# A change to a kernel

A Trainium2 kernel in raw Bass for eight cores. Each change is traced through the code before it is run; then its result is given, and at the end why.

## The inputs

From the reference program:

~~~python
D_MODEL = 1024
BATCH = 4
SEQ = 8192
DEPTH = 1
DEC_BATCH = 8
DEC_SEQ = 32
PAST_LEN = 4096
CHUNK = 64
D_MIX = D_MODEL
M_HEADS = 4
M_DIM = (D_MIX // 2) // M_HEADS
A_HEADS = 8
A_KV_HEADS = 2
A_GROUP = A_HEADS // A_KV_HEADS
A_DIM = (D_MIX // 2) // A_HEADS
WINDOW = 128
WIN_CHUNKS = WINDOW // CHUNK
D_FF = 4 * D_MODEL
EPS = 1e-6
M_W = M_HEADS * M_DIM
A_QW = A_HEADS * A_DIM
A_KW = A_KV_HEADS * A_DIM
SPLITS = (M_W, M_W, M_W, M_W, M_HEADS, M_HEADS, A_QW, A_KW, A_KW)
N_IN = sum(SPLITS)
def setup_inputs(seed: int = 0) -> dict:
    key = jax.random.key(seed)
    ks = jax.random.split(key, 24)
    f32 = jnp.float32
    wb = min(WINDOW, PAST_LEN)
    def nrm(k, shape, scale):
        return jax.random.normal(k, shape, f32) * scale
    b_i = nrm(ks[13], (DEPTH, M_HEADS), 0.1)
    b_f = jnp.linspace(3.0, 6.0, M_HEADS, dtype=f32)[None, :] + nrm(ks[14], (DEPTH, M_HEADS), 0.1)
    return {
        'x_prompt': nrm(ks[0], (BATCH, SEQ, D_MODEL), 1.0),
        'x_sample': nrm(ks[1], (DEC_BATCH, DEC_SEQ, D_MODEL), 1.0),
        'c_prompt': nrm(ks[2], (BATCH, D_MODEL), 1.0),
        'c_sample': nrm(ks[3], (DEC_BATCH, D_MODEL), 1.0),
        'cache_swa_k': nrm(ks[4], (DEPTH, DEC_BATCH, wb, A_KV_HEADS, A_DIM), 1.0),
        'cache_swa_v': nrm(ks[5], (DEPTH, DEC_BATCH, wb, A_KV_HEADS, A_DIM), 1.0),
        'state_mlstm_C': nrm(ks[6], (DEPTH, DEC_BATCH, M_HEADS, M_DIM, M_DIM), 0.1),
        'state_mlstm_n': nrm(ks[7], (DEPTH, DEC_BATCH, M_HEADS, M_DIM), 0.1),
        'state_mlstm_m': nrm(ks[8], (DEPTH, DEC_BATCH, M_HEADS), 1.0),
        'w_ada': nrm(ks[9], (DEPTH, D_MODEL, 6 * D_MODEL), 0.5 * D_MODEL ** -0.5),
        'b_ada': nrm(ks[10], (DEPTH, 6 * D_MODEL), 0.02),
        'g_norm1': 1.0 + nrm(ks[11], (DEPTH, D_MODEL), 0.02),
        'w_in': nrm(ks[12], (DEPTH, D_MODEL, N_IN), D_MODEL ** -0.5),
        'b_gates': jnp.concatenate([b_i, b_f], axis=-1),
        'g_q': 1.0 + nrm(ks[15], (DEPTH, A_DIM), 0.02),
        'g_k': 1.0 + nrm(ks[16], (DEPTH, A_DIM), 0.02),
        'sinks': nrm(ks[17], (DEPTH, A_HEADS), 0.5),
        'g_mlstm_out': 1.0 + nrm(ks[18], (DEPTH, M_HEADS, M_DIM), 0.02),
        'w_out': nrm(ks[19], (DEPTH, D_MIX, D_MODEL), D_MIX ** -0.5),
        'g_norm2': 1.0 + nrm(ks[20], (DEPTH, D_MODEL), 0.02),
        'w_up': nrm(ks[21], (DEPTH, D_MODEL, D_FF), D_MODEL ** -0.5),
        'w_down': nrm(ks[22], (DEPTH, D_FF, D_MODEL), D_FF ** -0.5),
    }
~~~

## The kernel

This version passes the check below. Parts that the changes do not touch are left out, as marked.

~~~python
import numpy as np
from contextlib import ExitStack
import concourse.bass as bass
import concourse.mybir as mybir
from concourse.bass_utils import run_bass_kernel_spmd
F32 = mybir.dt.float32
BF16 = mybir.dt.bfloat16
AF = mybir.ActivationFunctionType
ALU = mybir.AluOpType
AX = mybir.AxisListType
D = 1024
KC = 8
DFF = 4096
TS = 32
N_CORES = 8
EPS = 1e-6
TINY = 1e-36
KSCALE = float(128.0 ** -0.5)
# ... lines 19 to 24 stand in the diff
    NPT, NMT = NP // 512, NM // 512
    NBLK = 4 * NMT
    def din(name, shape, dt=F32):
        return nc.dram_tensor(name, list(shape), dt, kind="ExternalInput").ap()
# ... lines 29 to 45 stand in the diff
    onp_d = dout("onp", [128, 4]); omp_d = dout("omp", [4, 1])
# ... lines 47 to 50 left out
    with es:
        sems = {}
        def S(name):
            if name not in sems:
                sems[name] = es.enter_context(nc.semaphore(name))
            return sems[name]
        def sb(name, shape, dt):
# ... lines 58 to 74 stand in the diff
        xrs = sb("xrs", [128, KC, TS], F32)
# ... lines 76 to 80 left out
        hTp = [uT[:, 8 * i:8 * i + 8, :] for i in range(2)]
# ... lines 82 to 87 left out
        sqf = sb("sq", [128, KC * 128], F32)
        sq = sqf[:, :].rearrange("p (c t) -> p c t", t=128)
# ... lines 90 to 105 left out
        gz = sb("gz", [128, 4, 8], F32); lf = sb("lf", [128, 4, 4], F32)
        A12 = sb("A12", [128, 32], F32); G = sb("G", [128, 20], F32)
# ... lines 108 to 119 stand in the diff
        prev = lambda k: 4 if k == 0 else (k - 1) % 3
        ni = lambda k: k
        hTk = lambda k: hT[k % 2][:, :, 0:Tk(k)]
        tile_of = lambda k: (k - 1) // 4
        place = {}
# ... lines 125 to 133 left out
        def x1v(k):
            return xrs[:, :, :] if k == 0 else xb[k % 2][:, :, :]
# ... lines 136 to 167 left out
        def tensor_program(e):
# ... lines 169 to 200 left out
            def mod(j):
                e.wait_ge(S("ld_wa%d" % (j % 4)), 16 * (j // 4 + 1))
                pb = ring(("mod", j), "d_mod", j + 1)
                for q in range(4):
                    for kc in range(KC):
                        i = e.matmul(pb[:, q * 2:q * 2 + 2], lhsT=wa[j % 4][:, kc, q * 128:(q + 1) * 128], rhs=siluT[:, kc, :], start=(kc == 0), stop=(kc == KC - 1))
                i.then_inc(S("p_mod"), 1)
            def n1(i_, T):
                e.wait_ge(S("d_r1"), i_ + 1)
                pb = ring(("n1", i_), "a_rs1", 2 * i_ + 1)
                e.matmul(pb[:, 0:T], lhsT=ones_f[:, :], rhs=rs1[:, 0:T], start=True, stop=True).then_inc(S("p_n1"), 1)
            def n2(k):
                T = Tk(k)
                e.wait_ge(S("d_r2"), k + 1)
                pb = ring(("n2", k), "a_rs2", 2 * k + 1)
                e.matmul(pb[:, 0:T], lhsT=ones_f[:, :], rhs=rs2[:, 0:T], start=True, stop=True).then_inc(S("p_n2"), 1)
            def n1p(t):
                e.wait_ge(S("d_rp"), 4 * t + 4)
                e.matmul(ring(("n1p", t), "a_rsp", 2 * t + 1), lhsT=ones_f[:, :], rhs=rsp[t % 2], start=True, stop=True).then_inc(S("p_np"), 1)
            def pz(t):
                e.wait_ge(S("a_hgp"), t + 1)
# ... lines 222 to 230 stand in the diff
                e.wait_ge(S("d_vp"), 4 * t + 4)
                e.wait_ge(S("a_kp4"), 4 * t + 4)
                pp = ring2(("stp", t), "d_chp", 2 * t + 3)
                for h in range(4):
                    for b in range(4):
                        i = e.matmul(pp[:, h // 2, (h % 2) * 129:(h % 2 + 1) * 129], lhsT=Kp4[b][:, h * 128:(h + 1) * 128], rhs=vx4[b][:, h, :], start=(b == 0), stop=(b == 3))
                i.then_inc(S("p_stp"), 1)
# ... lines 238 to 247 stand in the diff
            def pgates_b(t):
                e.wait_ge(S("d_gtp"), 11 * t + 3)
                pp = pairs[place[("gtp", t)]]
# ... lines 251 to 253 left out
            def pgates_c(t):
                e.wait_ge(S("d_gtp"), 11 * t + 8)
                pp = pairs[place[("gtp", t)]]
                e.matmul(pp[:, 0, 256:264], lhsT=ones_f[0:4, :], rhs=RH[:, :], start=True, stop=True).then_inc(S("p_mbp"), 1)
            def aq(k):
                e.wait_ge(S("d_hg"), k + 1)
                tokmm(ring(("aq", k), "d_qn", k + 1), hTk(k), C_AQ, 512, Tk(k)).then_inc(S("p_aq"), 1)
            def qk(k, c0, key, rel, sem):
                T = Tk(k)
                pb = ring((key, k), rel, k + 1)
# ... lines 264 to 267 left out
            def vv(k):
                tokmm(ring(("v", k), "d_v", k + 1), hTk(k), C_V, 512, Tk(k)).then_inc(S("p_v"), 1)
            def oo(k):
                tokmm(ring(("o", k), "a_sg", 3 * k + 1), hTk(k), C_O, 512, Tk(k)).then_inc(S("p_o"), 1)
            def akvg(k):
                e.wait_ge(S("d_hg"), k + 1)
                rel = ("d_kn", 1 if k == 0 else 2) if k in (0, NBLK) else ("a_akv", 3 * (k + 1) + 3)
                tokmm(ring(("akv", k), rel[0], rel[1]), hTk(k), C_AK, 264, Tk(k)).then_inc(S("p_akv"), 1)
# ... lines 276 to 284 left out
            def gates_a(k):
                T = Tk(k)
                e.wait_ge(S("a_g"), 2 * k + 2)
                pb = ring(("gt", k), "d_gt", 10 * k + 10)
                e.matmul(pb[0:T, 0:4], lhsT=maskT[0:T, 0:T], rhs=lf[0:T, 0, :], start=True, stop=True)
                e.matmul(pb[0:4, 4:5], lhsT=lf[0:T, 0, :], rhs=ones_f[0:T, 0:1], start=True, stop=True).then_inc(S("p_nf"), 1)
            def gates_b(k):
                T = Tk(k)
                e.wait_ge(S("d_gt"), 10 * k + 3)
                e.transpose(out=bank(place[("gt", k)])[0:4, 128:128 + T], in_=A12[0:T, 0:4], identity=ident_f[0:T, 0:T]).then_inc(S("p_at"), 1)
            def gates_c(k):
                e.wait_ge(S("d_gt"), 10 * k + 8)
                e.matmul(bank(place[("gt", k)])[:, 256:264], lhsT=ones_f[0:4, :], rhs=RH[:, :], start=True, stop=True).then_inc(S("p_mb"), 1)
# ... lines 298 to 361 left out
            def mt(k):
# ... lines 363 to 366 left out
                for cc in range(KC):
                    src = qn if cc < 4 else mixB
                    i = e.transpose(out=pt[:, cc * 128:cc * 128 + T], in_=src[0:T, (cc % 4) * 128:(cc % 4 + 1) * 128], identity=ident_b[0:T, 0:T])
                i.then_inc(S("p_mt"), 1)
# ... lines 371 to 378 stand in the diff
                    for kc in range(KC):
                        i = e.matmul(pb[:, cc * 128:cc * 128 + T], lhsT=wout[:, kc, c * 128:(c + 1) * 128], rhs=mixT[:, kc, 0:T], start=(kc == 0), stop=(kc == KC - 1))
                i.then_inc(S("p_wo"), 1)
            pos = {}
            def ffn(k, x):
                u, groups = ffn_upto(k, x, pos)
                for kind, s in groups:
                    if kind == "up":
# ... lines 387 to 391 left out
                        pb = fring(("up", u, s), "a_re", 32 * u + s + 1)
# ... lines 393 to 395 left out
                    elif kind == "ups":
                        if s == 0:
                            e.wait_ge(S("d_h2s"), 1)
                        pb = fring(("ups", s), "a_us", s + 1)
# ... lines 400 to 403 left out
                    elif kind == "dn":
                        c, g = divmod(s, 4)
                        q = 16 * u + 8 + c
                        if g == 0:
                            e.wait_ge(S("ld_fs%d" % (q % 2)), 16 * (q // 2 + 1))
                            pb = fring(("dn", u, c), "d_y", 8 * u + c + 1)
                        if c == 0:
                            e.wait_ge(S("d_sq"), 32 * u + 8 * g + 8)
                        pb = bank(place[("dn", u, c)])
# ... lines 413 to 417 left out
                    else:
                        if s == 0:
                            e.wait_ge(S("d_us"), 8)
                        pb = fring(("dns", s), "d_ys", s + 1)
                        w = fs[s % 2].rearrange("p a b -> p (a b)").rearrange("p (j n) -> p j n", n=128)
                        for j in range(32):
                            i = e.matmul(pb[:, 0:TS], lhsT=w[:, j, :], rhs=uTs[:, j, :], start=(j == 0), stop=(j == 31))
# ... lines 425 to 436 stand in the diff
                if t > 0:
                    pstate(t - 1)
                for b in range(4):
# ... lines 440 to 445 stand in the diff
                        pgates_b(t)
                for b in range(4):
# ... lines 448 to 464 stand in the diff
                main = k <= NBLK
# ... lines 466 to 485 left out
                if main:
# ... lines 487 to 502 left out
                    num(k)
# ... lines 504 to 526 stand in the diff
                    ffn(k, 15)
                    gates_c(k + 1)
                ffn(k, 16)
        def scalar_program(e):
            last = {"sq": None}
# ... lines 532 to 536 left out
            def sq_free():
                if last["sq"] is not None:
                    e.wait_ge(S(last["sq"][0]), last["sq"][1])
            def sq1(i_, x, T):
                sq_free()
                act(sqf[:, 0:8 * T].rearrange("p (t c) -> p c t", c=KC), x, AF.Square, "a_sq1")
                last["sq"] = ("d_r1", i_ + 1)
# ... lines 544 to 595 left out
            def akv(k, pkey, sem, n, sl, T):
                e.wait_ge(S(sem), n)
                p = bank(place[pkey])
                act(vsw[sl][0:T, :, 0:64], p[0:T, 128:256].rearrange("p (k d) -> p k d", d=64), AF.Copy, "a_akv")
                e.wait_ge(S("p_kt"), k + 2)
                act(knb[0:T, :, :, :], p[0:T, 0:128].rearrange("p (k d) -> p k d", d=64).unsqueeze(2).to_broadcast([T, 2, 2, 64]), AF.Copy, "a_akv")
                act(knf[0:T, :], p[0:T, 0:128], AF.Square, "a_akv")
            def krs(k, sl, T):
                e.wait_ge(S("d_kr"), k + 2)
                act(rks[0:T, sl, :], rks[0:T, sl, :], AF.Ln, "a_krs", scale=1.0 / 64, bias=EPS)
                e.wait_ge(S("a_krs"), 2 * k + 3)
                act(rks[0:T, sl, :], rks[0:T, sl, :], AF.Exp, "a_krs", scale=-0.5)
            def kts(j, sl, T):
                e.wait_ge(S("p_kt"), j + 1)
                src = bank(place[("kt", j)]).bitcast(BF16)[:, 0:256].rearrange("p (k t) -> p k t", t=128)[:, :, 0:T]
                if j == 0:
                    act(kTs[sl][:, :, 0:T], src, AF.Copy, "a_kts")
                else:
                    act(kTs[sl][:, :, 0:T], src, AF.Identity, "a_kts", scale=gkp[:, 0:1])
            def gates_ln(k):
                T = Tk(k)
                e.wait_ge(S("d_gt"), 10 * k + 1)
                act(lf[0:T, 0, :], gz[0:T, 0, 4:8], AF.Exp, "a_g", scale=-1.0)
                e.wait_ge(S("a_g"), 2 * k + 1)
                act(lf[0:T, 0, :], lf[0:T, 0, :], AF.Ln, "a_g", bias=1.0)
            def gates_e(k):
                T = Tk(k)
                e.wait_ge(S("d_gt"), 10 * k + 10)
                act(E[k % 2][:, 0:12], G[:, 0:12], AF.Exp, "a_E")
# ... lines 625 to 674 left out
            def ssq(k):
# ... lines 676 to 678 left out
                pp = pairs[place[("num", k)]][0:T, :, 0:258].rearrange("p b (h v) -> p b h v", v=129)[:, :, :, 0:128]
# ... lines 680 to 688 left out
            def ffn(k, x):
                u, groups = ffn_upto(k, x, pos)
                for kind, s in groups:
# ... lines 692 to 697 left out
                    elif kind == "ups":
                        e.wait_ge(S("p_us"), s + 1)
                        act(uTs[:, 4 * s:4 * s + 4, :], bank(place[("ups", s)])[:, 0:4 * TS].rearrange("p (m t) -> p m t", t=TS), AF.Relu, "a_us")
# ... lines 701 to 710 stand in the diff
                pre_sq(1, b)
            for t in range(NPT):
                nxt, nxt2 = t + 1 < NPT, t + 2 < NPT
                if nxt:
                    pre_rs(t + 1)
                pre_g(t)
# ... lines 717 to 724 stand in the diff
                        pre_pass(t + 1, 2 * b, 2 * b + 2)
# ... lines 726 to 747 stand in the diff
                if main:
# ... lines 749 to 760 left out
                if k + 2 <= NBLK:
                    e.wait_ge(S("ld_xb%d" % (k % 2)), 16 * ((k + 2 + 1) // 2))
# ... lines 763 to 787 left out
                    fac(k)
# ... lines 789 to 796 stand in the diff
                ffn(k, 13)
                if k < NBLK:
                    krs(k + 1, slot(k + 1), 128)
                    kts(k + 3, slot(k + 1), 128)
                ffn(k, 14)
# ... lines 802 to 809 stand in the diff
                i = e.tensor_tensor(out=out, in0=a, in1=b, op=op)
                if sem is not None:
                    i.then_inc(S(sem), 1)
            def ts(out, a, s1, op, sem=None, s2=None, op1=None):
                i = e.tensor_scalar(out=out, in0=a, scalar1=s1, scalar2=s2, op0=op) if op1 is None else e.tensor_scalar(out=out, in0=a, scalar1=s1, scalar2=s2, op0=op, op1=op1)
                if sem is not None:
                    i.then_inc(S(sem), 1)
            def stt(out, a, s, b, op0, op1, sem=None):
                i = e.scalar_tensor_tensor(out=out, in0=a, scalar=s, in1=b, op0=op0, op1=op1)
                if sem is not None:
                    i.then_inc(S(sem), 1)
            def cp(out, a, sem=None):
                i = e.tensor_copy(out=out, in_=a)
                if sem is not None:
                    i.then_inc(S(sem), 1)
            def red(out, a, op, sem):
                e.tensor_reduce(out=out, in_=a, axis=AX.X, op=op).then_inc(S(sem), 1)
            def r1(i_, T):
                e.wait_ge(S("a_sq1"), i_ + 1)
                if i_ > 0:
                    e.wait_ge(S("d_h1"), i_)
                red(rs1[:, 0:T], sqf[:, 0:8 * T].rearrange("p (t c) -> p t c", c=KC), ALU.add, "d_r1")
            def h1(i_, x, dst, T):
                e.wait_ge(S("a_rs1"), 2 * i_ + 2)
                tt(dst, x, rs1[:, 0:T].unsqueeze(1).to_broadcast([128, KC, T]), ALU.mult, "d_h1")
# ... lines 835 to 842 left out
            def pre_r(t, b):
                e.wait_ge(S("a_sqp"), 4 * t + b + 1)
                if b == 0 and t >= 2:
                    e.wait_ge(S("d_hp"), 4 * t - 4)
                red(rsp[t % 2][:, b * 128:(b + 1) * 128], sqp[b % 2].rearrange("p (t c) -> p t c", c=KC), ALU.add, "d_rp")
            def pre_h(t, b):
                if b == 0:
                    e.wait_ge(S("a_rsp"), 2 * t + 2)
                    if t >= 2:
                        e.wait_ge(S("p_vp"), 4 * t - 4)
                tt(hTp[t % 2][:, :, b * 128:(b + 1) * 128], px(t, b), rsp[t % 2][:, b * 128:(b + 1) * 128].unsqueeze(1).to_broadcast([128, KC, 128]), ALU.mult, "d_hp")
# ... lines 854 to 901 left out
            def gates_z(k):
                T = Tk(k)
                e.wait_ge(S("p_akv"), k + 1)
                tt(gz[0:T, 0, :], bank(place[("akv", k)])[0:T, 256:264], bgb[0:T, :], ALU.add, "d_gt")
# ... lines 906 to 916 left out
            def gates_nf(k):
                T = Tk(k)
                e.wait_ge(S("p_nf"), k + 1)
                g = bank(place[("gt", k)])
                cp(A12[0:T, 4:8], g[0:T, 0:4], "d_gt")
                e.wait_ge(S("d_gt"), 10 * k + 2)
                tt(A12[0:T, 0:4], gz[0:T, 0, 0:4], A12[0:T, 4:8], ALU.add, "d_gt")
# ... lines 924 to 992 left out
            def den(k):
# ... lines 994 to 1005 left out
                e.wait_ge(S("d_ssr"), k + 1)
                stt(st2[0:T, 12:16], st2[0:T, 8:12], 128.0 * EPS, st2[0:T, 0:4], ALU.mult, ALU.add, "d_den")
            def mix(k):
# ... lines 1009 to 1011 left out
                pp = pairs[place[("num", k)]]
# ... lines 1013 to 1026 left out
            def x2(k, half):
                T = Tk(k)
# ... lines 1029 to 1044 stand in the diff
                if k > 0:
                    e.wait_ge(S("d_h2"), k)
# ... lines 1047 to 1066 left out
            def ffn(k, x):
                u, groups = ffn_upto(k, x, pos)
                for kind, s in groups:
# ... lines 1070 to 1075 left out
                    elif kind == "dn" and s % 4 == 3:
# ... lines 1077 to 1080 left out
                        if c == 0:
                            e.wait_ge(S("d_x2"), 2 * (4 * u + 4) + 2)
                        xv = xr[u % 2][:, c, :]
# ... lines 1084 to 1087 left out
            e.wait_ge(S("ld_c"), 16 * NCONST)
# ... lines 1089 to 1095 left out
            e.memset(mu[:], 0.0).then_inc(S("d_chp"), 1)
            e.wait_ge(S("a_sil"), 1)
            ts(sil_t[:], sil_t[:], 1.0, ALU.add, "d_sil")
            e.wait_ge(S("d_sil"), 1)
# ... lines 1100 to 1114 stand in the diff
            gammas(0, gn1T, 8)
            for b in range(4):
                pre_r(1, b)
            for t in range(NPT):
                nxt, nxt2 = t + 1 < NPT, t + 2 < NPT
                pre_z(t)
# ... lines 1121 to 1140 stand in the diff
                if nxt2:
                    pre_r(t + 2, 3)
# ... lines 1143 to 1168 stand in the diff
                end = 1 <= k <= NBLK + 1
# ... lines 1170 to 1212 left out
                if k == 0:
# ... lines 1214 to 1216 left out
                    cp(nvec[:], ChatS[:, :, 128], "d_nv")
# ... lines 1218 to 1228 stand in the diff
                    hg(k + 2)
                if k < NBLK:
                    kr(k + 1, 128, slot(k + 1))
# ... lines 1232 to 1250 stand in the diff
                ffn(k, 15)
# ... lines 1252 to 1256 left out
                if k == NBLK:
                    e.wait_ge(S("st_outs"), 48)
                    e.wait_ge(S("d_chat"), NBLK + 1)
                    cp(nvec[:], Chat[:, :, 128], "d_nv")
        def gpsimd_program(e):
            def load_wa(j):
                if j >= 4:
                    e.wait_ge(S("p_mod"), j - 3)
                e.dma_start(out=wa[j % 4][:], in_=wada_d[j]).then_inc(S("ld_wa%d" % (j % 4)), 16)
# ... lines 1266 to 1280 stand in the diff
                e.dma_start(out=wdn_s[i], in_=wdn_d[i]).then_inc(S(scr_sem(8 + i)), 16)
            e.dma_start(out=oks_d[0:128 - TS, :], in_=ck_d[TS:128, :]).then_inc(S("cc_out"), 16)
            e.dma_start(out=ovs_d[0:128 - TS, :], in_=cv_d[TS:128, :]).then_inc(S("cc_out"), 16)
            e.wait_ge(S("d_kn"), 1)
            e.dma_start(out=oks_d[128 - TS:128, :], in_=knS).then_inc(S("kv_outs"), 16)
            e.dma_start(out=ovs_d[128 - TS:128, :], in_=vfS).then_inc(S("kv_outs"), 16)
            e.wait_ge(S("d_chat"), 1)
            e.dma_start(out=oCs_d.rearrange("h d v -> d h v"), in_=ChatS[:, :, 0:128]).then_inc(S("st_outs"), 16)
            e.dma_start(out=oms_d, in_=muS[:]).then_inc(S("st_outs"), 16)
            e.wait_ge(S("d_nv"), 1)
            e.dma_start(out=ons_d, in_=nvec[:]).then_inc(S("st_outs"), 16)
            for u in range(NMT):
                if u == NMT - 1:
# ... lines 1294 to 1298 left out
                    e.dma_start(out=omp_d, in_=mu[:]).then_inc(S("st_outp"), 16)
                    e.dma_start(out=onp_d, in_=nvec[:]).then_inc(S("st_outp"), 16)
                for c in range(KC):
                    e.wait_ge(S("d_y"), 8 * u + c + 1)
                    e.dma_start(out=ym_d[u, c], in_=xr[u % 2][:, c, :]).then_inc(S("st_ya" if c < 4 else "st_yb"), 16)
# ... lines 1304 to 1306 left out
                if u + 2 < NMT:
                    e.wait_ge(S("st_ya"), 64 * (u + 1))
                    e.dma_start(out=xr[u % 2][:, 0:4, :], in_=xm_d[u + 2, :, 0:4, :]).then_inc(S("ld_xm%d" % (u % 2)), 16)
                    e.wait_ge(S("st_yb"), 64 * (u + 1))
                    e.dma_start(out=xr[u % 2][:, 4:8, :], in_=xm_d[u + 2, :, 4:8, :]).then_inc(S("ld_xm%d" % (u % 2)), 16)
# ... lines 1312 to 1316 left out
            e.wait_ge(S("kv_outp"), 32)
# ... lines 1318 to 1338 stand in the diff
                    e.wait_ge(S("p_mod"), 12)
# ... lines 1340 to 1343 left out
                if q >= 2:
                    nm, v = slab_free(q - 2)
# ... lines 1346 to 1357 stand in the diff
                e.dma_start(out=xr[t][:, 4:8, :], in_=xm_d[t, :, 4:8, :]).then_inc(S("ld_xr%d" % t), 16)
# ... lines 1359 to 1365 left out
        with nc.Block() as block:
            @block.tensor
            def _(e):
                tensor_program(e)
            @block.scalar
            def _(e):
                scalar_program(e)
            @block.vector
            def _(e):
                vector_program(e)
            @block.gpsimd
            def _(e):
# ... lines 1378 to 1383 left out
def _tables():
# ... lines 1385 to 1391 left out
    tA = np.zeros((128, 2, 4, 128), np.float32)
    tB = np.zeros((128, 2, 4, 128), np.float32)
# ... lines 1394 to 1398 left out
    maskT = (s <= t).astype(np.float32)
    return tA.reshape(128, 2, 512), tB.reshape(128, 2, 512), maskT
def _prep_inputs(inp, NM, NP, n_seq_halves=2):
    f = lambda a: np.ascontiguousarray(a, dtype=np.float32)
    xp = inp["x_prompt"]
    Bn, L, _ = xp.shape
    tA, tB, maskT = _tables()
    pc = lambda w: f(w.reshape(KC, 128, -1).transpose(1, 0, 2))
    xt = lambda x: f(x.reshape(-1, 512, KC, 128).transpose(0, 3, 2, 1))
# ... lines 1408 to 1426 stand in the diff
        bi, half = divmod(core, 2)
        m = dict(common)
        m["xm"] = xt(xp[bi, half * NM:(half + 1) * NM])
        if half == 0:
# ... lines 1431 to 1445 stand in the diff
    inp = {k: np.asarray(v) for k, v in inputs.items()}
    Bn, L, _ = inp["x_prompt"].shape
    NM = L // 2
    NP = NM
    key = (NM, NP)
    if key not in _PROG:
# ... lines 1452 to 1457 left out
    for core in range(N_CORES):
        bi, half = divmod(core, 2)
        y_p[bi, half * NM:(half + 1) * NM] = R[core]["ym"].transpose(0, 3, 1, 2).reshape(NM, D)
    y_s = np.stack([R[c]["ys"].transpose(2, 1, 0).reshape(TS, D) for c in range(N_CORES)], axis=0)
    last = [2 * b + 1 for b in range(Bn)]
# ... lines 1463 to 1474 left out
    return tuple(np.ascontiguousarray(o, dtype=np.float32) for o in outs)
~~~

## The check

Each version is built for the chip and then run in the instruction-level simulator with its race detector on. The run must end, and the outputs must be finite and agree with the reference within bounds. A version can fail by a data race, a semaphore race, a deadlock, NaN or inf, wrong values, a read of memory that it has not written, or a refusal by the build. The simulator fills memory that was never written with NaN and refuses most reads of bytes that still belong to an earlier tile. The race detector takes semaphore waits and drains, with what follows from them, as order. Queue order serves between TensorE's matmuls and transposes, except in the row-tile case below; on another engine it does not order a compute instruction's write after an earlier compute instruction's read, whatever the distance. It also counts as data races, when nothing orders them, two engines on one PSUM bank and 32-partition quadrant, reads included; two matmuls from different row tiles of one tiling mode into one bank and quadrant; and two Pool instructions in which different Q7 cores both read or both write the same 16 partitions, the cores being counted from each operand's start partition. A wait on an engine's compute instruction covers its earlier compute instructions. Most reads of SBUF or PSUM bytes last written under another tensor's name are refused, padding included.

## Change 1, to the kernel above

~~~diff
--- before.py
+++ after.py
@@ -19,6 +19,10 @@
 NA, NB_ = 1288, 1536
 C_K, C_V, C_AK, C_AV, C_G, C_Q, C_O, C_AQ = 0, 512, 1024, 1152, 1280, 1288, 1800, 2312
 NIN = NA + NB_
+CST = (("cT", 16), ("ident", 128), ("maskT", 128), ("flag", 1), ("b_adaT", 48), ("gn1T", 8), ("gn2T", 8), ("bg", 8), ("gq", 1), ("gk", 1),
+       ("gkt", 128), ("sinks", 8), ("gmo", 4), ("stm", 1), ("stnT", 4), ("w_g", 64))
+NCST = sum(n for _, n in CST)
+CAT = {nm: sum(n for _, n in CST[:i]) for i, (nm, _) in enumerate(CST)}
 def build_program(NM, NP):
     nc = bass.Bass("TRN2", target_bir_lowering=False)
     es = ExitStack()
@@ -29,17 +33,14 @@
     def dout(name, shape):
         return nc.dram_tensor(name, list(shape), F32, kind="ExternalOutput").ap()
     xm_d = din("xm", [NMT, 128, KC, 512]); xp_d = din("xp", [NPT, 128, KC, 512]); xs_d = din("xs", [128, KC, TS])
-    flag_d = din("flag", [128, 1])
-    cT_d = din("cT", [128, KC, 2])
-    wada_d = din("w_ada", [12, 128, KC, 512]); badaT_d = din("b_adaT", [128, 48])
-    gn1T_d = din("gn1T", [128, KC]); gn2T_d = din("gn2T", [128, KC])
-    wina_d = din("w_ina", [128, KC, NA]); winb_d = din("w_inb", [128, KC, NB_])
+    xmb_d = din("xmb", [NBLK, 128, KC * 128])
+    cst_d = din("cst", [128, NCST])
+    wada_d = din("w_ada", [12, 128, KC, 512])
+    wk_d = din("w_k", [128, KC, 512]); wv_d = din("w_v", [128, KC, 512]); wr_d = din("w_r", [128, KC, 264])
+    winb_d = din("w_inb", [128, KC, NB_])
     wout_d = din("w_out", [128, KC, D]); wup_d = din("w_up", [8, 128, KC, 512]); wdn_d = din("w_down", [8, 128, 32, 128])
-    bg_d = din("bg", [128, 8]); gq_d = din("gq", [128, 1]); gk_d = din("gk", [128, 1]); gkt_d = din("gkt", [128, 128])
-    sinks_d = din("sinks_b", [128, 8]); gmo_d = din("gmo", [128, 4])
     ck_d = din("ck", [128, 128]); cv_d = din("cv", [128, 128])
-    stC_d = din("stC", [4, 128, 128]); stnT_d = din("stnT", [128, 4]); stm_d = din("stm", [4, 1])
-    ident_d = din("ident", [128, 128]); maskT_d = din("maskT", [128, 128])
+    stC_d = din("stC", [4, 128, 128])
     tblA_d = din("tblA", [128, 2, 512]); tblB_d = din("tblB", [128, 2, 512])
     ym_d = dout("ym", [NMT, KC, 128, 512]); ys_d = dout("ys", [128, KC, TS])
     okp_d = dout("okp", [128, 128]); ovp_d = dout("ovp", [128, 128]); oCp_d = dout("oCp", [4, 128, 128])
@@ -58,17 +59,19 @@
             return es.enter_context(nc.sbuf_tensor("sb_" + name, list(shape), dt))
         pairs = [es.enter_context(nc.psum_tensor("psp%d" % i, [128, 2, 512], F32)) for i in range(4)]
         bank = lambda i: pairs[i // 2][:, i % 2, :]
-        ident_f = sb("ident_f", [128, 128], F32); ident_b = sb("ident_b", [128, 128], BF16)
-        maskT = sb("maskT", [128, 128], F32); ones_f = sb("ones_f", [128, 128], F32)
+        cst = sb("cst", [128, NCST], F32)
+        C = {nm: cst[:, CAT[nm]:CAT[nm] + n] for nm, n in CST}
+        ident_f, maskT, flag, badaT, gn1T, gn2T, bgb = C["ident"], C["maskT"], C["flag"], C["b_adaT"], C["gn1T"], C["gn2T"], C["bg"]
+        gq8, gkp, gkt, esink, gmo, nvec = C["gq"], C["gk"], C["gkt"], C["sinks"], C["gmo"], C["stnT"]
+        cT = C["cT"].rearrange("p (k r) -> p k r", r=2)
+        muS = C["stm"][0:4, :]
+        wg = sb("wg", [128, KC, 8], BF16)
+        ident_b = sb("ident_b", [128, 128], BF16)
+        ones_f = sb("ones_f", [128, 128], F32)
         tblA = sb("tblA", [128, 2, 512], BF16); tblB = sb("tblB", [128, 2, 512], BF16)
-        flag = sb("flag", [128, 1], F32)
-        cT = sb("cT", [128, KC, 2], F32); siluT = sb("siluT", [128, KC, 2], BF16); sil_t = sb("sil_t", [128, KC, 2], F32)
-        badaT = sb("badaT", [128, 48], F32); modT = sb("modT", [128, 48, 2], F32)
-        gn1T = sb("gn1T", [128, KC], F32); gn2T = sb("gn2T", [128, KC], F32)
+        siluT = sb("siluT", [128, KC, 2], BF16); sil_t = sb("sil_t", [128, KC, 2], F32)
+        modT = sb("modT", [128, 48, 2], F32)
         gam = sb("gam", [128, 2, 2, KC], F32)
-        bgb = sb("bgb", [128, 8], F32)
-        gq8 = sb("gq8", [128, 1], F32); gkp = sb("gkp", [128, 1], F32); gkt = sb("gkt", [128, 128], F32)
-        esink = sb("esink", [128, 8], F32); gmo = sb("gmo", [128, 4], F32)
         win = sb("win", [128, KC, NIN], BF16); wout = sb("wout", [128, KC, D], BF16)
         xr = [sb("xr%d" % i, [128, KC, 512], F32) for i in range(2)]
         xb = [sb("xb%d" % i, [128, KC, 128], F32) for i in range(2)]
@@ -108,12 +111,11 @@
         E = [sb("E%d" % i, [128, 20], F32) for i in range(2)]
         MB = sb("MB", [128, 8], F32)
         bm = sb("bm", [4, 1], F32); M4 = sb("M4", [4, 1], F32); RH = sb("RH", [4, 8], F32)
-        mu = sb("mu", [4, 1], F32); muS = sb("muS", [4, 1], F32)
-        sqp = [sqf[:, :], xb[1][:, :, :].rearrange("p c t -> p (c t)")]
+        mu = sb("mu", [4, 1], F32)
+        sqp = [sqf[:, :], wout[:, 0:2, :].rearrange("p a b -> p (a b)").bitcast(F32)]
         rsp = [PmA[:, 2 * i:2 * i + 2, :].rearrange("p a b -> p (a b)").bitcast(F32) for i in range(2)]
-        nvec = sb("nvec", [128, 4], F32)
         sta = sb("sta", [128, 8], F32); st2 = sb("st2", [128, 16], F32); st3 = sb("st3", [128, 8], F32)
-        NCONST = 15
+        NCONST = 1
         Tk = lambda k: TS if k == 0 else 128
         rr = lambda k: 1 if k == 0 else 0
         slot = lambda k: 3 if k == 0 else k % 3
@@ -222,9 +224,11 @@
                 pb = ring(("z", t), "d_gtp", 11 * t + 1)
                 for b in range(4):
                     for kc in range(KC):
-                        i = e.matmul(pb[:, b * 8:b * 8 + 8], lhsT=hTp[t % 2][:, kc, b * 128:(b + 1) * 128], rhs=win[:, kc, C_G:C_G + 8], start=(kc == 0), stop=(kc == KC - 1))
+                        i = e.matmul(pb[:, b * 8:b * 8 + 8], lhsT=hTp[t % 2][:, kc, b * 128:(b + 1) * 128], rhs=wg[:, kc, :], start=(kc == 0), stop=(kc == KC - 1))
                 i.then_inc(S("p_z"), 1)
             def pkv(t, b, c0, key, rel, sem):
+                if t == 0 and b == 0:
+                    e.wait_ge(S("ld_wk" if key == "pk" else "ld_wv"), 16)
                 pb = ring((key, t, b), rel, 4 * t + b + 1)
                 tokmm(pb, hTp[t % 2][:, :, b * 128:(b + 1) * 128], c0, 512, 128).then_inc(S(sem), 1)
             def pstate(t):
@@ -238,10 +242,9 @@
             def pgates_a(t):
                 e.wait_ge(S("a_gp"), 2 * t + 2)
                 pp = ring2(("gtp", t), "d_gtp", 11 * t + 9)
-                for b in range(4):
-                    e.matmul(pp[:, 0, 4 * b:4 * b + 4], lhsT=maskT[:, :], rhs=lf[:, b, :], start=True, stop=(b == 0))
-                    for c in range(b):
-                        e.matmul(pp[:, 0, 4 * b:4 * b + 4], lhsT=ones_f[:, :], rhs=lf[:, c, :], start=False, stop=(c == b - 1))
+                e.matmul(pp[:, 0, 0:16], lhsT=maskT[:, :], rhs=lf[:, :, :], start=True, stop=False)
+                for d in range(1, 4):
+                    e.matmul(pp[:, 0, 4 * d:16], lhsT=ones_f[:, :], rhs=lf[:, 0:4 - d, :], start=False, stop=(d == 3))
                 for b in range(4):
                     i = e.matmul(pp[0:4, 0, 16:17], lhsT=lf[:, b, :], rhs=ones_f[:, 0:1], start=(b == 0), stop=(b == 3))
                 i.then_inc(S("p_nfp"), 1)
@@ -371,8 +374,6 @@
             def wo(k, half):
                 T = Tk(k)
                 e.wait_ge(S("a_mt"), k + 1)
-                if k == 1:
-                    e.wait_ge(S("d_fold"), 1)
                 pb = ring(("wo", k, half), "d_x2", 2 * k + half + 1)
                 for cc in range(4):
                     c = 4 * half + cc
@@ -425,12 +426,14 @@
                         i.then_inc(S("p_ds"), 1)
             e.wait_ge(S("ld_c"), 16 * NCONST)
             e.wait_ge(S("d_sil"), 3)
+            for j in range(2):
+                mod(j)
             n1p(0)
-            for j in range(4):
+            for j in range(2, 4):
                 mod(j)
             for t in range(NPT):
                 if t == 0:
-                    e.wait_ge(S("ld_wina"), 16)
+                    e.wait_ge(S("d_wg"), 1)
                 if t + 1 < NPT:
                     n1p(t + 1)
                 pz(t)
@@ -440,6 +443,9 @@
                     pkv(t, b, C_K, "pk", "a_kp4", "p_kp4")
                     if b == 3:
                         pgates_c(t)
+                        if t == NPT - 1:
+                            n1(ni(0), TS)
+                            n1(ni(1), 128)
                     if b == 1:
                         pgates_a(t)
                     if b == 2:
@@ -448,17 +454,16 @@
                     pkv(t, b, C_V, "pv4", "d_vp", "p_vp")
                 for j in MODS.get(t, []):
                     mod(j)
+            e.wait_ge(S("ld_wr"), 16)
+            akvg(0)
+            gates_a(0)
             pstate(NPT - 1)
             tokmm(ring(("pkv", 0), "a_akv", 3), hTp[(NPT - 1) % 2][:, :, 384:512], C_AK, 256, 128).then_inc(S("p_pkv"), 1)
+            gates_b(0)
             kt(0, 128)
             kt(1, 128)
-            n1(ni(0), TS)
-            n1(ni(1), 128)
-            akvg(0)
-            gates_a(0)
+            gates_c(0)
             kt(2, TS)
-            gates_b(0)
-            gates_c(0)
             ring_state["pool"] = list(range(2, 8))
             ring_state["at"] = 0
             for k in range(NBLK + 6):
@@ -504,23 +509,18 @@
                     ffn(k, 10)
                     lg(k, 3)
                 ffn(k, 11)
-                if k == 1:
-                    e.wait_ge(S("d_dg"), KC)
-                    pp = ring2(("ga1",), "d_fold", 1)
-                    for c in range(KC):
-                        i = e.matmul(pp[:, c // 4, (c % 4) * 128:(c % 4 + 1) * 128], lhsT=ones_f[:, :], rhs=sq[:, c, :], start=True, stop=True)
-                    i.then_inc(S("p_ga1"), 1)
                 if k < NBLK:
                     akvg(k + 1)
                 if 1 <= k <= NBLK + 1:
                     n2(k - 1)
                 ffn(k, 12)
+                if k < NBLK:
+                    gates_a(k + 1)
                 if main:
                     pv(k, 0)
                     pv(k, 1)
                 ffn(k, 13)
                 if k < NBLK:
-                    gates_a(k + 1)
                     kt(k + 3, 128)
                     ffn(k, 14)
                     gates_b(k + 1)
@@ -701,10 +701,10 @@
             e.wait_ge(S("ld_c"), 16 * NCONST)
             act(sil_t[:], cT[:], AF.Exp, "a_sil", scale=-1.0)
             act(esink[:], esink[:], AF.Exp, "a_sil")
+            for b in range(4):
+                pre_sq(0, b)
             e.wait_ge(S("ld_ck"), 32)
             act(knb[:, :, :, :], knf[:, :].rearrange("p (k d) -> p k d", d=64).unsqueeze(2).to_broadcast([128, 2, 2, 64]), AF.Copy, "a_ckb")
-            for b in range(4):
-                pre_sq(0, b)
             pre_rs(0)
             pre_pass(0, 0, KC)
             for b in range(4):
@@ -717,8 +717,14 @@
                 if nxt2:
                     pre_sq(t + 2, 0)
                     pre_sq(t + 2, 1)
+                if not nxt:
+                    e.wait_ge(S("ld_xs"), 16)
+                    sq1(ni(0), x1v(0), TS)
                 for b in range(4):
                     pre_k(t, b)
+                    if b == 1 and not nxt:
+                        e.wait_ge(S("ld_xb1"), 16)
+                        sq1(ni(1), x1v(1), 128)
                     if b == 3:
                         pre_e(t)
                     if nxt:
@@ -726,22 +732,18 @@
                 if nxt2:
                     pre_sq(t + 2, 2)
                     pre_sq(t + 2, 3)
-            kts(0, 4, 128)
-            akv(-1, ("pkv", 0), "p_pkv", 1, 0, 128)
-            kts(1, 0, 128)
-            krs(-1, 0, 128)
-            e.wait_ge(S("ld_xs"), 16)
-            sq1(ni(0), x1v(0), TS)
             rstd1(ni(0), TS)
-            e.wait_ge(S("ld_xb1"), 16)
-            sq1(ni(1), x1v(1), 128)
             rstd1(ni(1), 128)
             e.wait_ge(S("d_gt"), 1)
+            gates_ln(0)
+            akv(-1, ("pkv", 0), "p_pkv", 1, 0, 128)
+            krs(-1, 0, 128)
+            kts(0, 4, 128)
+            kts(1, 0, 128)
             akv(0, ("akv", 0), "p_akv", 1, 3, TS)
-            gates_ln(0)
+            gates_e(0)
             krs(0, 3, TS)
             kts(2, 3, TS)
-            gates_e(0)
             for k in range(NBLK + 6):
                 main = k <= NBLK
                 end = 1 <= k <= NBLK + 1
@@ -789,8 +791,8 @@
                 ffn(k, 11)
                 if k < NBLK:
                     e.wait_ge(S("d_gt"), 10 * (k + 1) + 1)
+                    gates_ln(k + 1)
                     akv(k + 1, ("akv", k + 1), "p_akv", k + 2, slot(k + 1), 128)
-                    gates_ln(k + 1)
                 if end:
                     rstd2(k - 1)
                 ffn(k, 12)
@@ -802,8 +804,6 @@
                 ffn(k, 15)
                 if k < NBLK:
                     gates_e(k + 1)
-                if k == 1:
-                    last["sq"] = ("p_ga1", 1)
                 ffn(k, 16)
         def vector_program(e):
             def tt(out, a, b, op, sem=None):
@@ -1029,16 +1029,13 @@
                 e.wait_ge(S("p_wo"), 2 * k + half + 1)
                 pb = bank(place[("wo", k, half)]).rearrange("p (c t) -> p c t", t=128)[:, :, 0:T]
                 xv = x2v(k)[:, 4 * half:4 * half + 4, :]
-                if k == 0:
-                    for c in range(4):
-                        stt(xv[:, c, :], pb[:, c, :], modT[:, 16 + 4 * half + c, 1:2], xv[:, c, :], ALU.mult, ALU.add, "d_x2" if c == 3 else None)
-                else:
-                    if half == 0 and (k - 1) % 4 == 0:
-                        if tile_of(k) < 2:
-                            e.wait_ge(S("ld_xr%d" % tile_of(k)), 16 * (NPT // 2) + 32)
-                        else:
-                            e.wait_ge(S("ld_xm%d" % (tile_of(k) % 2)), 32 * (tile_of(k) // 2))
-                    tt(xv, xv, pb, ALU.add, "d_x2")
+                if k > 0 and half == 0 and (k - 1) % 4 == 0:
+                    if tile_of(k) < 2:
+                        e.wait_ge(S("ld_xr%d" % tile_of(k)), 16 * (NPT // 2) + 32)
+                    else:
+                        e.wait_ge(S("ld_xm%d" % (tile_of(k) % 2)), 32 * (tile_of(k) // 2))
+                for c in range(4):
+                    stt(xv[:, c, :], pb[:, c, :], modT[:, 16 + 4 * half + c, rr(k):rr(k) + 1], xv[:, c, :], ALU.mult, ALU.add, "d_x2" if c == 3 else None)
             def r2(k):
                 T = Tk(k)
                 e.wait_ge(S("a_sq2"), k + 1)
@@ -1100,15 +1097,16 @@
             e.reciprocal(out=sil_t[:], in_=sil_t[:]).then_inc(S("d_sil"), 1)
             e.wait_ge(S("d_sil"), 2)
             tt(siluT[:], sil_t[:], cT[:], ALU.mult, "d_sil")
+            cp(wg[:, :, :].rearrange("p k g -> p (k g)"), C["w_g"], "d_wg")
+            for b in range(4):
+                pre_r(0, b)
+            for b in range(4):
+                pre_h(0, b)
             e.wait_ge(S("ld_ck"), 32)
             e.wait_ge(S("d_chp"), 1)
             cp(vsw[4][:, :, 0:64], vf[:, :].rearrange("p (k d) -> p k d", d=64), "d_vs")
             e.wait_ge(S("ld_st"), 16)
             cp(ChatS[:, :, 128], nvec[:], "d_n0")
-            for b in range(4):
-                pre_r(0, b)
-            for b in range(4):
-                pre_h(0, b)
             for j in range(4):
                 mod_add(j)
             e.wait_ge(S("d_mod"), 4)
@@ -1121,20 +1119,30 @@
                 if nxt:
                     pre_h(t + 1, 0)
                     pre_h(t + 1, 1)
+                if not nxt:
+                    r1(ni(0), TS)
                 if t > 0:
                     pre_chat(t - 1)
                 if nxt:
                     pre_h(t + 1, 2)
                     pre_h(t + 1, 3)
                 pre_nf(t)
+                if not nxt:
+                    r1(ni(1), 128)
                 if nxt2:
                     pre_r(t + 2, 0)
                 pre_m(t)
                 if nxt2:
                     pre_r(t + 2, 1)
                 pre_g(t)
+                if not nxt:
+                    e.wait_ge(S("ld_xs"), 16)
+                    h1(ni(0), x1v(0), hTk(0), TS)
+                    hg(0)
                 pre_v(t, 0)
                 pre_v(t, 1)
+                if not nxt:
+                    h1(ni(1), x1v(1), hTk(1), 128)
                 if nxt2:
                     pre_r(t + 2, 2)
                 pre_v(t, 2)
@@ -1143,26 +1151,20 @@
                 pre_v(t, 3)
                 for j in MODS.get(t, []):
                     mod_add(j)
+            gates_z(0)
             pre_chat(NPT - 1)
             kr(-1, 128, 0)
+            gates_nf(0)
             e.wait_ge(S("d_chp"), 2 * NPT + 1)
             ts(Chat[:], Chat[:], flag[:, 0:1], ALU.mult, "d_flag")
+            gates_m(0)
             ts(mu[:], mu[:], flag[0:4, 0:1], ALU.mult, "d_flag")
             e.wait_ge(S("a_akv"), 1)
             ts(vsw[0][:], vsw[0][:], flag[:, 0:1], ALU.mult, "d_flag")
-            r1(ni(0), TS)
-            e.wait_ge(S("ld_xs"), 16)
-            h1(ni(0), x1v(0), hTk(0), TS)
-            hg(0)
-            r1(ni(1), 128)
-            h1(ni(1), x1v(1), hTk(1), 128)
-            hg(1)
-            gates_z(0)
-            gates_nf(0)
-            gates_m(0)
             gates_g(0)
             kr(0, TS, 3)
             kv_keep(0, TS, 3)
+            hg(1)
             e.wait_ge(S("d_flag"), 3)
             for k in range(NBLK + 6):
                 main = k <= NBLK
@@ -1218,11 +1220,6 @@
                     e.wait_ge(S("ld_wout"), 16)
                     for h in range(4):
                         ts(wout[:, h, :], wout[:, h, :], gmo[:, h:h + 1], ALU.mult, "d_wout" if h == 3 else None)
-                if k == 1:
-                    e.wait_ge(S("d_r2"), 1)
-                    e.wait_ge(S("d_ssr"), 2)
-                    for c in range(KC):
-                        ts(sq[:, c, :], ident_f[:, :], modT[:, 16 + c, 0:1], ALU.mult, "d_dg")
                 if k < NBLK:
                     gates_z(k + 1)
                 if k + 2 <= NBLK:
@@ -1232,19 +1229,13 @@
                 if end:
                     h2(k - 1)
                 ffn(k, 12)
+                if k < NBLK:
+                    gates_nf(k + 1)
                 if main:
                     pvn(k)
                     if k == 2:
                         e.memset(vsw[0][:, :, 64:65], 1.0)
-                if k == 1:
-                    e.wait_ge(S("p_ga1"), 1)
-                    pp = pairs[place[("ga1",)]]
-                    for kc in range(KC):
-                        for n in range(2):
-                            tt(wout[:, kc, n * 512:(n + 1) * 512], wout[:, kc, n * 512:(n + 1) * 512], pp[:, n, :], ALU.mult, "d_fold" if (kc, n) == (KC - 1, 1) else None)
                 ffn(k, 13)
-                if k < NBLK:
-                    gates_nf(k + 1)
                 ffn(k, 14)
                 if k < NBLK:
                     gates_m(k + 1)
@@ -1266,15 +1257,18 @@
             e.wait_ge(S("ld_c"), 16 * NCONST)
             for j in range(4):
                 load_wa(j)
-            e.dma_start(out=win[:, :, 0:NA], in_=wina_d).then_inc(S("ld_wina"), 16)
+            e.dma_start(out=win[:, :, C_K:C_K + 512], in_=wk_d).then_inc(S("ld_wk"), 16)
+            e.dma_start(out=win[:, :, C_V:C_V + 512], in_=wv_d).then_inc(S("ld_wv"), 16)
             for j in range(4, 8):
                 load_wa(j)
+            e.dma_start(out=win[:, :, C_AK:NA], in_=wr_d).then_inc(S("ld_wr"), 16)
             e.dma_start(out=win[:, :, NA:NIN], in_=winb_d).then_inc(S("ld_winb"), 16)
-            e.dma_start(out=wout[:], in_=wout_d).then_inc(S("ld_wout"), 16)
             e.dma_start(out=tblA[:], in_=tblA_d).then_inc(S("ld_tbl"), 16)
             e.dma_start(out=tblB[:], in_=tblB_d).then_inc(S("ld_tbl"), 16)
             for j in range(8, 12):
                 load_wa(j)
+            e.wait_ge(S("d_rp"), 4 * NPT)
+            e.dma_start(out=wout[:], in_=wout_d).then_inc(S("ld_wout"), 16)
             for i in range(8):
                 e.dma_start(out=wup_s[i], in_=wup_d[i]).then_inc(S(scr_sem(i)), 16)
             for i in range(8):
@@ -1318,21 +1312,18 @@
             e.wait_ge(S("st_outs"), 48)
             e.wait_ge(S("st_outp"), 48)
         def sync_program(e):
-            for dst, src in ((cT, cT_d), (ident_f, ident_d), (maskT, maskT_d), (flag, flag_d), (badaT, badaT_d), (gn1T, gn1T_d), (gn2T, gn2T_d),
-                             (bgb, bg_d), (gq8, gq_d), (gkp, gk_d), (gkt, gkt_d), (esink, sinks_d), (gmo, gmo_d), (muS, stm_d), (nvec, stnT_d)):
-                e.dma_start(out=dst[:], in_=src).then_inc(S("ld_c"), 16)
+            e.dma_start(out=cst[:], in_=cst_d).then_inc(S("ld_c"), 16)
             e.dma_start(out=xr[0][:], in_=xp_d[0]).then_inc(S("ld_xr0"), 16)
+            e.wait_ge(S("p_mod"), 3)
+            e.dma_start(out=xr[1][:], in_=xp_d[1]).then_inc(S("ld_xr1"), 16)
             e.dma_start(out=knf[:], in_=ck_d).then_inc(S("ld_ck"), 16)
             e.dma_start(out=vf[:], in_=cv_d).then_inc(S("ld_ck"), 16)
             e.dma_start(out=ChatS[:, :, 0:128], in_=stC_d.rearrange("h d v -> d h v")).then_inc(S("ld_st"), 16)
             e.dma_start(out=xrs[:], in_=xs_d).then_inc(S("ld_xs"), 16)
-            e.wait_ge(S("p_mod"), 4)
-            e.dma_start(out=xr[1][:], in_=xp_d[1]).then_inc(S("ld_xr1"), 16)
             def load_xb(k):
                 if k >= 3:
                     e.wait_ge(S("d_h1"), ni(k - 2) + 1)
-                b = (k - 1) % 4
-                e.dma_start(out=xb[k % 2][:], in_=xm_d[tile_of(k), :, :, b * 128:(b + 1) * 128]).then_inc(S("ld_xb%d" % (k % 2)), 16)
+                e.dma_start(out=xb[k % 2][:], in_=xmb_d[k - 1].rearrange("p (c t) -> p c t", t=128)).then_inc(S("ld_xb%d" % (k % 2)), 16)
             def load_slab(q):
                 u, i = divmod(q, 16)
                 if q == 0:
@@ -1346,12 +1337,14 @@
                     e.wait_ge(S(nm), v)
                 src = wup_s[i] if i < 8 else wdn_s[i - 8].rearrange("p j n -> p (j n)").rearrange("p (a b) -> p a b", b=512)
                 e.dma_start(out=fs[q % 2][:], in_=src).then_inc(S("ld_fs%d" % (q % 2)), 16)
-            for t in range(2, NPT):
+            for t in range(2, NPT + 1):
+                if t == min(3, NPT):
+                    load_xb(1)
+                    load_xb(2)
+                if t == NPT:
+                    break
                 e.wait_ge(S("d_hp"), 4 * (t - 2) + 4)
                 e.dma_start(out=xr[t % 2][:], in_=xp_d[t]).then_inc(S("ld_xr%d" % (t % 2)), 16)
-            e.wait_ge(S("d_rp"), 4 * NPT)
-            load_xb(1)
-            load_xb(2)
             for t in range(min(2, NMT)):
                 e.wait_ge(S("d_hp"), 4 * (NPT - 2 + t) + 4)
                 e.dma_start(out=xr[t][:, 0:4, :], in_=xm_d[t, :, 0:4, :]).then_inc(S("ld_xr%d" % t), 16)
@@ -1408,19 +1401,20 @@
     w_in = inp["w_in"][0]
     wq, wk, wv, wo_, wi, wf, waq, wak, wav = np.split(w_in, [512, 1024, 1536, 2048, 2052, 2056, 2568, 2696], axis=1)
     common = {
-        "w_ada": f(inp["w_ada"][0].reshape(KC, 128, 12, 512).transpose(2, 1, 0, 3)), "b_adaT": f(inp["b_ada"][0].reshape(48, 128).T),
-        "gn1T": f(inp["g_norm1"][0].reshape(KC, 128).T), "gn2T": f(inp["g_norm2"][0].reshape(KC, 128).T),
-        "w_ina": pc(np.concatenate([wk, wv, wak, wav, wi, wf], axis=1)), "w_inb": pc(np.concatenate([wq, wo_, waq], axis=1)),
+        "w_ada": f(inp["w_ada"][0].reshape(KC, 128, 12, 512).transpose(2, 1, 0, 3)),
+        "w_k": pc(wk), "w_v": pc(wv), "w_r": pc(np.concatenate([wak, wav, wi, wf], axis=1)), "w_inb": pc(np.concatenate([wq, wo_, waq], axis=1)),
         "w_out": pc(inp["w_out"][0]),
         "w_up": f(inp["w_up"][0].reshape(KC, 128, 8, 512).transpose(2, 1, 0, 3)),
         "w_down": f(inp["w_down"][0].reshape(32, 128, 8, 128).transpose(2, 1, 0, 3)),
-        "bg": f(np.tile(inp["b_gates"][0].reshape(1, 8), (128, 1))),
-        "gq": f(np.tile(inp["g_q"][0], 2).reshape(128, 1)),
-        "gk": f(np.tile(inp["g_k"][0], 2).reshape(128, 1)),
-        "gkt": f(np.tile(inp["g_k"][0][None, :], (128, 2))),
-        "sinks_b": f(np.tile(inp["sinks"][0][None, :], (128, 1))),
-        "gmo": f(inp["g_mlstm_out"][0].T),
-        "ident": np.eye(128, dtype=np.float32), "maskT": maskT, "tblA": tA, "tblB": tB,
+        "tblA": tA, "tblB": tB,
+    }
+    shared = {
+        "ident": np.eye(128), "maskT": maskT, "b_adaT": inp["b_ada"][0].reshape(48, 128).T,
+        "gn1T": inp["g_norm1"][0].reshape(KC, 128).T, "gn2T": inp["g_norm2"][0].reshape(KC, 128).T,
+        "bg": np.tile(inp["b_gates"][0].reshape(1, 8), (128, 1)), "gq": np.tile(inp["g_q"][0], 2).reshape(128, 1),
+        "gk": np.tile(inp["g_k"][0], 2).reshape(128, 1), "gkt": np.tile(inp["g_k"][0][None, :], (128, 2)),
+        "sinks": np.tile(inp["sinks"][0][None, :], (128, 1)), "gmo": inp["g_mlstm_out"][0].T,
+        "w_g": pc(np.concatenate([wi, wf], axis=1)).reshape(128, 64),
     }
     maps = []
     for core in range(N_CORES):
@@ -1431,15 +1425,15 @@
             m["xp"] = np.zeros((NP // 512, 128, KC, 512), np.float32)
         else:
             m["xp"] = xt(xp[bi, 0:NP])
-        m["flag"] = np.full((128, 1), float(half), np.float32)
+        m["xmb"] = f(xp[bi, half * NM:(half + 1) * NM].reshape(-1, 128, KC, 128).transpose(0, 3, 2, 1)).reshape(-1, 128, KC * 128)
         m["xs"] = f(inp["x_sample"][core].reshape(TS, KC, 128).transpose(2, 1, 0))
         c2 = np.stack([inp["c_prompt"][bi], inp["c_sample"][core]], axis=0)
-        m["cT"] = f(c2.reshape(2, KC, 128).transpose(2, 1, 0))
+        own = {"flag": np.full((128, 1), float(half)), "cT": c2.reshape(2, KC, 128).transpose(2, 1, 0).reshape(128, 16),
+               "stnT": inp["state_mlstm_n"][0, core].T, "stm": np.concatenate([inp["state_mlstm_m"][0, core].reshape(4, 1), np.zeros((124, 1))], axis=0)}
+        m["cst"] = f(np.concatenate([own[nm] if nm in own else shared[nm] for nm, _ in CST], axis=1))
         m["ck"] = f(inp["cache_swa_k"][0, core].reshape(128, 128))
         m["cv"] = f(inp["cache_swa_v"][0, core].reshape(128, 128))
         m["stC"] = f(inp["state_mlstm_C"][0, core])
-        m["stnT"] = f(inp["state_mlstm_n"][0, core].T)
-        m["stm"] = f(inp["state_mlstm_m"][0, core].reshape(4, 1))
         maps.append(m)
     return maps
 def kernel(**inputs):
~~~

### Trace

1. Hunks, in order.
 - Lines 19 to 110: fifteen constant tensors become columns of one `cst` [128, NCST]. Other new inputs are `xmb`, `w_k`, `w_v` and `w_r`; a bf16 tensor `wg` is new too.
 - Lines 111 to 119: `sqp[1]` moves from `xb[1]` to the first two slabs of `wout`, and `NCONST` becomes 1.
 - Tensor: `pz` reads `wg`; `pkv` waits on `ld_wk`/`ld_wv`; `pgates_a` has fewer matmuls; the `ga1` fold goes; two mods precede `n1p(0)`; `n1(0)` and `n1(1)` move into the last prefix tile; the tail is reordered; `gates_a` moves up.
 - Scalar: `pre_sq(0,b)` moves before `ld_ck`; `sq1(0)` and `sq1(1)` move into the last tile; the tail is reordered.
 - Vector: `x2` scales by `modT`; `wg` is cast; `r1`, `h1`, `hg(0)` move into the last tile; the `wout` fold goes; `gates_nf` moves up.
 - Pool and sync queues: split weight loads, `wout` load after `d_rp`, `xb` loads earlier.
 - Host: constants are packed in the order of `CST`.

2. Constants. The widths are 16+128+128+1+48+8+8+8+1+1+128+8+4+1+4+64 = 556 columns, 2224 bytes per partition, replacing separate tensors of much the same size. The host builds `[... for nm, _ in CST]`, so the columns match. `stm` is padded to 128 rows and read as `C["stm"][0:4, :]`. One DMA gives 16 on `ld_c`, which is `16 * NCONST`. Closed by those lines.

3. `wg`. The host's `pc(...)` gives [128, 8, 8], flattened to 64. `cp(wg..., C["w_g"], "d_wg")` follows Vector's `ld_c` wait, and the tensor queue has `e.wait_ge(S("d_wg"), 1)` before `pz(0)`. Gate order is `wi`, `wf`, as before. Sound.

4. `pgates_a`. The first matmul writes columns 0:16 with `maskT` over all four blocks. For d = 1, 2, 3 the output 4d:16 adds the sums of blocks 0 to 3-d. Block 3 gets its own prefix plus blocks 2, 1, 0. Only the first has `start=True`, and the later ones add where its bits are set. The following group at column 16 clears bits, not data, and nothing is added to 0:16 after it. The arithmetic holds; `lf[:, :, :]` has 16 contiguous elements per partition against 16 output columns.

5. `sqp[1]` in `wout`: 2 x 1024 bf16 is 1024 fp32, the size needed. Could the weight load overwrite it early? The pool queue has `e.wait_ge(S("d_rp"), 4 * NPT)` just before it, so every `pre_r` has read its squares.

6. Start-up order. Sync waits `p_mod` 3 before loading `xr[1]` and then the caches. `mod(2)` follows `n1p(0)`, which needs `d_rp` 4. Scalar now does `pre_sq(0,b)` before its `ld_ck` wait, and Vector does `pre_r(0,b)` before its own, so `d_rp` reaches 4 without the caches. The loop does not close on itself here.

7. Weights. `pkv` takes `ld_wk` for key "pk" and `ld_wv` otherwise at t = 0, b = 0; `akvg(0)` and the `C_AK` matmul follow `ld_wr`. Each old `ld_wina` read has a covering wait on the tensor queue.

8. Early `xb` loads. With NPT = 8, sync reaches `t == min(3, NPT)` at t = 3 and issues `load_xb(1)` and `load_xb(2)`, neither with a wait for k below 3. The printed earlier user of `xb[1]`, the old `sqp[1]`, is gone. Later reads wait on `ld_xb1`; lines that might alias `xb` are left out.

9. Does `sq1(0)` overwrite `sqf` while Vector reads it? Scalar's `pre_rs(7)` runs in trip t = 6; its body is left out, but `n1p(7)`, which it must consume, waits `d_rp` 32. That would put all `pre_r` reads earlier.

10. Next, the moved Vector block, by hand for the last trip t = 7 (`nxt` False). The order is: `pre_z(7)`; `r1(ni(0), TS)`; `pre_chat(6)`; `pre_nf(7)`; `r1(ni(1), 128)`; `pre_m(7)`; `pre_g(7)`; then `h1(ni(0), ...)` and `hg(0)`; `pre_v(7,0)`, `pre_v(7,1)`; `h1(ni(1), ...)`. Is there a wait inside `r1` that depends on `h1`? The body reads:
 `e.wait_ge(S("a_sq1"), i_ + 1)`, then `if i_ > 0: e.wait_ge(S("d_h1"), i_)`, then `red(rs1...)`.
 `ni = lambda k: k`, so `r1(ni(1), 128)` has i_ = 1 and waits for `d_h1` >= 1.

11. Who raises `d_h1`? `h1` ends in `tt(dst, ..., ALU.mult, "d_h1")`, one increment per call. The first call is `h1(ni(0), ...)`, which Vector's own program places after `pre_g(7)`, hence behind the blocked wait. In the version before, the order was `r1(0)`, `h1(0)`, `hg(0)`, `r1(1)`, so the value was 1 when `r1(1)` waited. The numbering agrees with `load_xb`, which waits `d_h1` at `ni(k - 2) + 1`, one increment per block. So `d_h1` stays 0 and Vector stops for ever.

12. Can another engine free it? `h1` is a Vector function and the Vector queue is strict FIFO. The wait also guards something real: `rs1` is a single buffer, and `h1(0)` reads the block-0 factors in it. Tensor then stops in `pgates_c(7)`, which waits `d_gtp` 11*7+8 from Vector's `pre_m(7)`. Its next `n1` calls, and Scalar's `rstd1` behind them, starve too. Scalar itself does reach `sq1(1)`: `sq_free` asks for `d_r1` 1, given by `r1(0)`.

13. The rest, briefly. `x2` now applies `modT[:, 16 + ..., rr(k)]` for all k, matching the removed fold of the column-0 gate into `wout` for k >= 1. Removing `ga1` takes its `d_fold`, `d_dg` and `p_ga1` waits together with their increments. `gates_a(k+1)` and `gates_nf(k+1)` move up in matching places on Tensor and Vector.

14. Weighing. The self-wait in step 10 is met in the last prefix tile on every schedule, before any output block. The other places, as far as they are printed, are closed, and no earlier certain fault was found. The forecast is a deadlock: Vector waiting in `r1(ni(1), 128)` for a `d_h1` that only its own later `h1(ni(0), ...)` gives.

Verdict before the run: it deadlocks (chance of passing: 3 in 100).

### Result

The version deadlocked.

~~~text
DeadlockException: Deadlock detected!
simulate(): machine quiescent with 5 timeline(s) still parked — deadlock:
  Core 0: DVE waits for an instruction of its own.
  Core 0: DVE is stuck at I-19654 (EventSemaphore, just before kernel.py:826): d_h1 (Sem222) is 0 and must be >= 1. DVE I-19672 (TensorTensor, kernel.py:810) would add 1, but comes 18 instructions after this wait, on the same engine; 32 more instructions would add to it.
  Core 0: ACT is stuck at I-16266 (EventSemaphore, just before kernel.py:533): d_gtp (Sem118) is 80 and must be >= 88. DVE I-19657 (TensorReduce, kernel.py:826) would add 1, but comes 3 instructions after I-19654, where DVE is stuck; 7 more instructions would add to it.
  Core 0: SP is stuck at I-24279 (EventSemaphore, just before kernel.py:1326): d_h1 (Sem222) is 0 and must be >= 2. DVE I-19672 (TensorTensor, kernel.py:810) would add 1, but comes 18 instructions after I-19654, where DVE is stuck; 32 more instructions would add to it.
  Core 0: PE is stuck at I-1535 (EventSemaphore, just before kernel.py:260): d_gtp (Sem118) is 80 and must be >= 85. DVE I-19657 (TensorReduce, kernel.py:826) would add 1, but comes 3 instructions after I-19654, where DVE is stuck; 7 more instructions would add to it.
  Core 0: PL is stuck at I-24072 (EventSemaphore, just before kernel.py:1279): d_kn (Sem142) is 0 and must be >= 1. DVE I-19737 (TensorCopy, kernel.py:822) would add 1, but comes 83 instructions after I-19654, where DVE is stuck; 1 more instruction would add to it.
~~~

## Trying a fix

Steps 10 to 12 found it: DVE I-19654 needs d_h1 >= 1, which I-19672 supplies later. r1(ni(1)) must follow h1(ni(0)), before pre_v(7,0). Similarly, gates_b(0) precedes kt(0), although likely kr(-1), before gates_nf(0), needs akv(-1), which waits for p_kt 1; kt(0) must lead.

~~~diff
--- before.py
+++ after.py
@@ -460,6 +460,6 @@
             pstate(NPT - 1)
             tokmm(ring(("pkv", 0), "a_akv", 3), hTp[(NPT - 1) % 2][:, :, 384:512], C_AK, 256, 128).then_inc(S("p_pkv"), 1)
+            kt(0, 128)
             gates_b(0)
-            kt(0, 128)
             kt(1, 128)
             gates_c(0)
@@ -1128,6 +1128,4 @@
                     pre_h(t + 1, 3)
                 pre_nf(t)
-                if not nxt:
-                    r1(ni(1), 128)
                 if nxt2:
                     pre_r(t + 2, 0)
@@ -1140,4 +1138,5 @@
                     h1(ni(0), x1v(0), hTk(0), TS)
                     hg(0)
+                    r1(ni(1), 128)
                 pre_v(t, 0)
                 pre_v(t, 1)
~~~

Tensor's n1(0) needs only r1(0), so Scalar can reach rstd1(0) after pre_e(7), h1(0) raises d_h1 to 1, and r1(1) then frees n1(1) before the V matmuls. kt(0) ahead of gates_b(0) lets akv(-1) write knb; gates_b takes no ring slot, so placement stays. The risk is an alias of hT or a wait in hg, kr or rstd1, whose bodies are left out, and races hidden behind the deadlock. A pass is somewhat more likely than not. Chance of passing: 64 in 100.

The patched version passed the check.

The run confirms that `r1(ni(1), 128)` after `hg(0)` ends the self-wait: a cure, not run on a chip. `n1(ni(1), 128)` now holds Tensor's last V matmuls behind `h1(ni(0), ...)`. The `kt(0, 128)` swap guessed at `kr` and was not tested alone. "Needs only r1(0)" is false: `n1` also takes a slot from `ring`, and `n1(ni(0), TS)` stands behind `pgates_c(7)`, which waits for `pre_m(7)`.

## Why change 1 failed

On an in-order queue, a wait is met only by increments from instructions ahead of it, or from instructions on other queues that do not themselves depend on anything behind the wait. The rule comes from the code and the message, with the Trainium skill's PSUM page, which calls the VectorE queue strict FIFO. Before the change, `h1(ni(0), ...)` stood between the two `r1` calls.

The tail falls under the same rule across three queues, if `kr` waits for the squares of `akv`. Before the change `kt(0, 128)` stood ahead of `gates_b(0)` on Tensor, so `akv(-1, ...)` on Scalar could pass its `p_kt` wait without `gates_nf(0)` on Vector. With `gates_b(0)` first, Tensor waits for Vector, Vector for Scalar and Scalar for Tensor. The swap of `kt(0, 128)` opens that loop. `gates_b` uses the slot already in `place`, so the order of the ring's slots stays.

A chip would hang on the self-wait too (not run).

The trace in hindsight. The forecast was right. Step 14 goes too far in calling the other printed places closed, since no step traced the reordered tail. There, `akv(-1, ...)` waits for `kt(0, 128)`, behind `gates_b(0)`, which waits for `d_gt` 3 from `gates_nf(0)`, behind `kr(-1, 128, 0)`. The body of `kr` is left out; the `d_kr` wait in `krs` suggests that `kr` needs the squares from `akv`. The failing run never reached that place, and the patched version has the swap, so no run shows that second loop on its own.

Steps 10 and 11 decided the result: the wait for `d_h1` >= 1 precedes the only kind of call that increments it. Step 12 named the place where Tensor stops, and its count agrees with the message.

Its claim that Scalar reaches `sq1(1)` passes over `pre_k`, whose body is left out. The result settles it: Vector had passed the `a_sq1` wait for 2 before stopping on `d_h1`. Step 9 rested on the unprinted `pre_rs`, and step 8 left aliases of `xb` open; the patched version's pass shows no fault there in the simulator, with those lines kept.

To carry over. When a call is moved up an engine's in-order queue, list every wait inside it with its index filled in, and check that no increment it needs comes from a call now standing later on that same queue, directly or through the waits of other engines.
